# A change to a kernel

A Trainium2 kernel in raw Bass. Each change is traced through the code before it is run; then its result is given, and at the end why.

## The inputs

From the reference program:

~~~python
D_MODEL = 1024
BATCH = 1
SEQ = 512
DEPTH = 2
DEC_BATCH = 8
DEC_SEQ = 1
PAST_LEN = 2048
PAGE_SIZE = 128
N_MIXERS = 2
NSA_HEADS = 16
NSA_KV_HEADS = 4
HEAD_DIM = 64
NSA_GROUP = NSA_HEADS // NSA_KV_HEADS
NSA_Q = NSA_HEADS * HEAD_DIM
NSA_KV = NSA_KV_HEADS * HEAD_DIM
NSA_IN = NSA_Q + 6 * NSA_KV + 3 * NSA_HEADS
BLOCK = 64
TOP_BLOCKS = 16
N_LOCAL_BLOCKS = 2
WINDOW = 512
QUERY_BLOCK = 16
FORCE_SCORE = 1e4
HGRN_HEADS = 8
HGRN_DK = D_MODEL // HGRN_HEADS
HGRN_DV = D_MODEL // HGRN_HEADS
HGRN_CHUNK = 64
N_BUCKETS = 32
MAX_DISTANCE = 1024
D_FF = ((8 * D_MODEL + 3 * 256 - 1) // (3 * 256)) * 256
N_NSA = (DEPTH + 1) // 2
N_HGRN = DEPTH // 2
kernel_name = "nsa_hgrn2_hybrid_step"
_drawn_inputs = setup_inputs
def setup_inputs(seed: int = 0) -> dict:
    key = jax.random.key(seed)
    ks = jax.random.split(key, 24)
    n_pages = PAST_LEN // PAGE_SIZE
    n_used = DEC_BATCH * n_pages
    pool = n_used + (n_used + 3) // 4
    win_buf = min(WINDOW, PAST_LEN)
    nrm = jax.random.normal
    f32 = jnp.float32
    page_table = jax.random.permutation(ks[0], pool)[:n_used].reshape(DEC_BATCH, n_pages).astype(jnp.int32)
    return {
        "x_prompt": nrm(ks[1], (BATCH, SEQ, D_MODEL), f32),
        "x_sample": nrm(ks[2], (DEC_BATCH, DEC_SEQ, D_MODEL), f32),
        "cache_cmp_kv": nrm(ks[3], (N_NSA, pool, PAGE_SIZE, 2, NSA_KV_HEADS, HEAD_DIM), f32),
        "cache_slc_kv": nrm(ks[4], (N_NSA, pool, PAGE_SIZE, 2, NSA_KV_HEADS, HEAD_DIM), f32),
        "state_win_kv": nrm(ks[5], (N_NSA, DEC_BATCH, win_buf, 2, NSA_KV_HEADS, HEAD_DIM), f32),
        "state_hgrn": 0.5 * nrm(ks[6], (N_HGRN, DEC_BATCH, HGRN_HEADS, HGRN_DK, HGRN_DV), f32),
        "page_table": page_table,
        "norm_w": 1.0 + 0.05 * nrm(ks[7], (DEPTH, 4, D_MODEL), f32),
        "nsa_w_in": nrm(ks[8], (N_NSA, D_MODEL, NSA_IN), f32) * D_MODEL ** -0.5,
        "nsa_w_out": nrm(ks[9], (N_NSA, NSA_Q, D_MODEL), f32) * NSA_Q ** -0.5,
        "nsa_cmp_pe": 0.1 * nrm(ks[10], (N_NSA, 2, BLOCK, HEAD_DIM), f32),
        "nsa_cmp_w1": nrm(ks[11], (N_NSA, 2, BLOCK * HEAD_DIM, HEAD_DIM), f32) * (BLOCK * HEAD_DIM) ** -0.5,
        "nsa_cmp_w2": nrm(ks[12], (N_NSA, 2, HEAD_DIM, HEAD_DIM), f32) * HEAD_DIM ** -0.5,
        "rel_bias": 0.5 * nrm(ks[13], (N_BUCKETS, NSA_HEADS), f32),
        "hgrn_w_in": nrm(ks[14], (N_HGRN, D_MODEL, 4 * D_MODEL), f32) * D_MODEL ** -0.5,
        "hgrn_w_out": nrm(ks[15], (N_HGRN, D_MODEL, D_MODEL), f32) * D_MODEL ** -0.5,
        "hgrn_norm_w": 1.0 + 0.05 * nrm(ks[16], (N_HGRN, HGRN_DV), f32),
        "hgrn_lb_logits": nrm(ks[17], (DEPTH, HGRN_HEADS * HGRN_DK), f32),
        "ffn_w_gu": nrm(ks[18], (DEPTH, D_MODEL, 2 * D_FF), f32) * D_MODEL ** -0.5,
        "ffn_w_down": nrm(ks[19], (DEPTH, D_FF, D_MODEL), f32) * D_FF ** -0.5,
    }
def setup_inputs(seed=0):
    import zlib
    import numpy as np
    out = dict(_drawn_inputs(seed))
    spreads = {}
    factors = {}
    for name, (base, spread) in spreads.items():
        noise = np.random.default_rng([zlib.crc32(name.encode()), seed]).standard_normal(out[name].shape)
        drawn = base * np.exp(spread * noise) if base else spread * noise
        out[name] = __import__('jax').numpy.asarray(drawn.astype(out[name].dtype))
    for name, factor in factors.items():
        out[name] = (out[name] * factor).astype(out[name].dtype)
    return out
~~~

## The kernel

This version passes the check below. Parts that the changes do not touch are left out, as marked.

~~~python
import math
from contextlib import ExitStack
import numpy as np
import concourse.bass as bass
from concourse import mybir
F32 = mybir.dt.float32
F32R = mybir.dt.float32r
I32 = mybir.dt.int32
ALU = mybir.AluOpType
ACT = mybir.ActivationFunctionType
AX = mybir.AxisListType.X
P = 128
D_MODEL = 1024
KC = D_MODEL // P
SEQ = 512
NB = 8
T = SEQ + NB
TH = T // 2
# ... lines 19 to 33 left out
HH = 8
NSA_UNITS = 21
HGRN_UNITS = 32
EPS = 1e-6
# ... lines 38 to 43 left out
FINE = (0, 1, 2, 4, 8, 16)
HEAD_TILES = 3
class Seq:
    def __init__(self, eng, sem, base=0):
        self.eng, self.sem, self.base, self.n = eng, sem, base, 0
    def __call__(self, ins):
        ins.then_inc(self.sem, 1)
        self.n += 1
        return self.n
    def wait(self, n=None):
        self.eng.wait_ge(self.sem, self.base + (self.n if n is None else n))
    def link(self, ins):
        self(ins)
        self.wait()
# ... lines 58 to 60 left out
        sb = lambda n, s, d=F32: ctx.enter_context(nc.sbuf_tensor(n, s, d))
        sem = lambda n: ctx.enter_context(nc.semaphore(n))
# ... lines 63 to 66 left out
        self.ident = sb("ident", [P, P])
        self.ones = sb("ones", [P, P])
# ... lines 69 to 73 left out
        self.psum_free = [sem(f"unit_evacuated{s}") for s in range(RING)]
        self.loads = [0] * RING
        self.done = [0] * RING
        self.freed = [1] * RING
def pairs(ap):
    return ap.rearrange("p (h t) -> p h t", h=2)
# ... lines 80 to 101 left out
def linear(c, name, w, n_units, subs, kcs, src, evac, nxt, scale=None, beside=None, norm=None, early=None, late=None, work=None, unrolled=False, first=None, start=0):
    nc = c.nc
    tiles = n_units * subs
    loops, rest = tiles // RING, tiles % RING
    per = 2 if work is not None else RING // subs
    base_load, base_done, base_free = list(c.loads), list(c.done), list(c.freed)
    cut_here = not isinstance(src, tuple)
    with ExitStack() as ctx:
# ... lines 110 to 116 stand in the diff
            xh, xl = [ctx.enter_context(nc.sbuf_tensor(f"{name}_x_{n}", [P, kcs, T], F32R)) for n in ("hi", "lo")]
            x_hi, x_lo = [nc.alloc_semaphore(f"{name}_x_{n}_cut") for n in ("hi", "lo")]
        else:
            xh, xl = src
        post, ssq, y, sq = norm or (None, None, None, None)
        means = (norm is not None) + (post is not None)
        if norm is not None:
            summed, inverse, rooted, scaled, squared, added, own_done = [nc.alloc_semaphore(f"{name}_{n}") for n in
                ("token_sums", "inverse_means", "roots", "scaled", "squares", "squares_added", "chain")]
            x_new = [nc.alloc_semaphore(f"{name}_x_new{j}") for j in range(2)]
        block = ctx.enter_context(nc.Block())
        def rounds(eng, cut, first_done=None, tail=None):
# ... lines 129 to 147 left out
            for s in range(rest):
# ... lines 149 to 168 stand in the diff
        def ready(eng, j, i):
# ... lines 170 to 177 left out
        def _(sp):
# ... lines 179 to 208 left out
        def _(act):
            def cut(i, s):
                act.wait_ge(c.loaded[s], i * 16 + 16 * base_load[s])
                slot_free(act, i, s)
                act.activation(wh[:, s % 2, 0:kcs * P], c.ring[:, s, 0:kcs * P], ACT.Copy).then_inc(c.hi_cut[s], 1)
            def cut_source():
                if post is not None:
                    root(1)
                for k in range(kcs):
# ... lines 218 to 221 left out
                    if norm is not None:
                        if k >= 2:
                            act.wait_ge(added, k - 1)
                        act.activation(sq[:, k % 2, :], src[:, k, :], ACT.Square).then_inc(squared, 1)
            def root(n):
                act.wait_ge(inverse, n)
# ... lines 228 to 234 stand in the diff
                dve.wait_ge(c.loaded[s], i * 16 + 16 * base_load[s])
                slot_free(dve, i, s)
                dve.wait_ge(c.hi_cut[s], i + (base_done[s] + 1))
                dve.tensor_tensor(wl[:, s % 2, 0:kcs * P], c.ring[:, s, 0:kcs * P], wh[:, s % 2, 0:kcs * P].bitcast(F32),
                                  ALU.subtract).then_inc(c.lo_cut[s], 1)
            def cut_source():
# ... lines 241 to 265 left out
            def tail():
                if post is not None:
                    dve.wait_ge(scaled, kcs)
                dve.wait_ge(added, kcs)
                inverse_mean(ps[2])
                dve.wait_ge(rooted, means)
# ... lines 272 to 278 left out
                                             ALU.subtract).then_inc(x_lo, 1)
# ... lines 280 to 286 stand in the diff
                for k in range(1, kcs, 2):
                    pool.wait_ge(scaled, k + 1)
                    pool.tensor_tensor(src[:, k, :], src[:, k, :], y[:, 1, :], ALU.add).then_inc(x_new[1], 1)
                    pool.wait_ge(x_new[1], k // 2 + 1)
            if first is not None:
                first.gpsimd(pool)
            (rounds if work is None else rounds_beside)(pool, None)
        @block.tensor
        def _(pe):
# ... lines 296 to 326 left out
            def add_squares(k):
                pe.wait_ge(squared, k + 1)
                token_sums(ps[2], sq[:, k % 2, :], k == 0, k == kcs - 1).then_inc(added, 1)
# ... lines 330 to 335 left out
            for s in range(max(start, 1), RING):
                if s == 2 and norm is not None:
                    pe.wait_ge(inverse, means)
                one(s, 0)
# ... lines 340 to 345 stand in the diff
                        one(s, i)
# ... lines 347 to 353 left out
def evac_nsa(c, HT):
    def evac(eng, ps, j, i, ready):
        if eng is not c.nc.vector or j is None:
            return
        n = i * RING + j
        ready(eng, j, i)
        eng.tensor_tensor(pairs((c.XW[:, n, :] if n < KC else HT[:, n - KC, :])), ps[j][:, :, 0:TH], pairs(c.rstd[:, :]),
                          ALU.mult).then_inc(c.psum_free[j], 1)
# ... lines 362 to 393 left out
COLS = [slice(h * TH, (h + 1) * TH) for h in range(2)]
class Crossing:
    def __init__(self, c, name, Y, post_w, scale, xs, bank, sq, ssq, by_pool):
        sem = lambda n: c.nc.alloc_semaphore(f"{name}_{n}")
# ... lines 398 to 406 stand in the diff
        pool.wait_ge(self.squared, x + 1)
        pool.wait_ge(self.added, x + 1)
        pool.tensor_tensor(total, total, new, ALU.add).then_inc(self.added, 1)
    def sums(self, pe, h, x):
        pe.wait_ge(self.added, x + 1)
        pe.matmul(self.bank[:, h, 0:TH], self.c.ones[:, :], self.ssq[:, COLS[h]], start=True, stop=True)\
          .then_inc(self.summed, 1)
# ... lines 414 to 417 left out
    def post_mean(self, dve, own, h):
        dve.wait_ge(self.summed, h + 1)
        self.mean(dve, own, h)
    def root(self, act, n, t):
        act.wait_ge(self.inverse, n)
        act.activation(self.c.rstd[:, t], self.c.rstd[:, t], ACT.Sqrt).then_inc(self.rooted, 1)
# ... lines 424 to 437 left out
    def cut(self, act, h, k):
        t = COLS[h]
        act.wait_ge(self.x_new, h * KC + k + 1)
        act.activation(self.xs[0][:, k, t], self.c.X[:, k, t], ACT.Copy, scale=self.scale[:, k:k + 1]).then_inc(self.x_hi, 1)
# ... lines 442 to 446 left out
    def square(self, act, h, k, buffers):
        n = h * KC + k
# ... lines 449 to 454 stand in the diff
        pe.matmul(self.bank[:, h, 0:TH], self.c.ones[:, :], self.sq[:, n % buffers, :], start=k == 0, stop=k == KC - 1)\
          .then_inc(self.x_added, 1)
class Layer:
    PRE = 3
    ROUNDS = 2 * FF // RING
    DOWN = 6 * RING
    def __init__(self, c, name, w, nxt, post_w, scale, hidden, xs, ws, sq, ssq, ps, x_ready=None, out=None):
        nc = c.nc
        sem = lambda n: nc.alloc_semaphore(f"{name}_{n}")
        self.c, self.w, self.nxt, self.hidden, self.xs, self.ps, self.sq, self.x_ready, self.out_y = \
            c, w, nxt, hidden, xs, ps, sq, x_ready, out
        self.ws = ws
        self.loads, self.done, self.freed = list(c.loads), list(c.done), list(c.freed)
# ... lines 468 to 479 left out
        self.end = Crossing(c, f"{name}_end", c.XW, post_w[1], scale[1], xs, ps[3], sq, ssq,
                            [list(range(1, KC)), list(range(1, KC)) if out is None else list(range(1, KC, 2))])
# ... lines 482 to 484 left out
        self.evac = evac_swiglu(c, hidden[0], hidden[1], a_t, g_t, (self.silu, sem("hidden_made"), self.used_h))
# ... lines 486 to 489 left out
        self.base_down = 2 + self.ROUNDS
# ... lines 491 to 499 left out
        evac, ready, ps, done = self.evac, self.ready, self.ps, self.done
# ... lines 501 to 545 left out
    def scalar(self, act):
        c, ps, Y, mid, end = self.c, self.ps, self.c.XW, self.mid, self.end
        def cut(n, slot, at=None, kcs=KC):
            s = n % RING if at is None else at[1]
            if at is None:
                act.wait_ge(c.loaded[s], 16 * (self.loads[s] + 2 + n // RING))
            else:
                act.wait_ge(c.loaded[s], at[0] * 16 + 16 * (self.loads[s] + 2))
            act.activation(self.w_hi[slot][:, 0:kcs * P], c.ring[:, s, 0:kcs * P], ACT.Copy).then_inc(c.hi_cut[s], 1)
# ... lines 555 to 618 left out
        for n in range(self.DOWN + 2):
# ... lines 620 to 631 left out
                down_out(n // 2 - 1, 0)
# ... lines 633 to 644 stand in the diff
            end.root(act, 1, COLS[0])
        if self.nxt is None:
            return
# ... lines 648 to 658 stand in the diff
        own, own_end = Seq(dve, mid.chain), Seq(dve, end.chain)
        def cut(n, slot, at=None, kcs=KC):
            s = n % RING if at is None else at[1]
            if at is None:
                dve.wait_ge(c.hi_cut[s], self.done[s] + 3 + n // RING)
            else:
                dve.wait_ge(c.hi_cut[s], at[0] + (self.done[s] + 3))
            dve.tensor_tensor(self.w_lo[slot][:, 0:kcs * P], c.ring[:, s, 0:kcs * P],
                              self.w_hi[slot][:, 0:kcs * P].bitcast(F32), ALU.subtract).then_inc(c.lo_cut[s], 1)
# ... lines 668 to 705 left out
        dve.wait_ge(mid.x_added, 2 * KC)
        own.link(dve.tensor_scalar(pairs(c.rstd[:, :]), mid.bank[:, :, 0:TH], 1.0 / D_MODEL, EPS, ALU.mult, ALU.add))
        dve.reciprocal(c.rstd[:, :], c.rstd[:, :]).then_inc(mid.inverse, 1)
        dve.wait_ge(mid.rooted, 3)
# ... lines 710 to 715 stand in the diff
            if n == 0:
                self.evac(dve, self.ps, RING - 1, self.ROUNDS - 1, self.ready)
            if n == 17:
                end.post_mean(dve, own_end, 0)
            if n == 18:
                dve.wait_ge(end.rooted, 1)
                dve.wait_ge(self.down_half_out, RING)
                for j in range(RING):
                    dve.wait_ge(c.psum_free[j], self.freed[j] + self.base_down + 1)
            if 18 <= n < 22:
                for k in (2 * n - 36, 2 * n - 35):
                    end.update(dve, own_end, 0, k)
# ... lines 728 to 737 stand in the diff
        if self.nxt is None:
# ... lines 739 to 743 left out
        for k in range(KC):
            end.rest(dve, 1, k)
            if k + 3 < KC:
# ... lines 747 to 753 stand in the diff
            if half is None:
                mid.add(pool, n, pairs(ssq[:, :]), self.mq[n % 2])
# ... lines 756 to 780 left out
        for u in range(RING, 8):
            end.add(pool, u, ssq[:, COLS[0]], self.sq[:, u % 2, :])
        pool.wait_ge(self.down_half_out, RING)
# ... lines 784 to 789 stand in the diff
    def tensor(self, pe):
        c, ps, mid, end, done, freed = self.c, self.ps, self.mid, self.end, self.done, self.freed
# ... lines 792 to 808 left out
        def gate_up(bank, slot, halves=(0, 1), first=None, each=None):
            for k in range(KC):
                if first is not None:
                    pe.wait_ge(first.x_lo, halves[0] * KC + k + 1)
                mm = products(bank, slot, self.xs, k, k, halves, k == 0, k == KC - 1)
                if each is not None:
                    each(k)
            return mm
        def down(n, halves=(0, 1)):
# ... lines 818 to 820 left out
            for k in range(SUBK):
# ... lines 822 to 824 left out
                mm = products(ps[u % RING], n % 2, self.hidden, k, x, halves, sub == 0 and k == 0, sub == 1 and k == SUBK - 1)
# ... lines 826 to 833 stand in the diff
            pe.wait_ge(c.psum_free[n], freed[n])
# ... lines 835 to 884 left out
        if self.nxt is None:
# ... lines 886 to 905 stand in the diff
PAGES_A_CHUNK = 16
# ... lines 907 to 910 left out
class Attention:
    def __init__(self, c, ctx, HT, kcT, vcS, arena):
        nc = c.nc
        sb = lambda n, s: ctx.enter_context(nc.sbuf_tensor(n, s, F32))
# ... lines 915 to 924 left out
        self.gates = sb("sample_gates", [P, 3])
# ... lines 926 to 934 left out
        ps = [ctx.enter_context(nc.psum_tensor(f"row_ps{j}", [P, 512], F32)) for j in range(2)]
        made, moved = [nc.alloc_semaphore(f"row_{n}") for n in ("products", "scaled")]
        oh_in = nc.alloc_semaphore("row_onehot_loaded")
        block = ctx.enter_context(nc.Block())
        @block.sync
        def _(sp):
            sp.dma_start(oh, d["onehot_rows"][:, 0]).then_inc(oh_in, 16)
            sp.dma_start(tabs[:, :], d["tabs"]).then_inc(oh_in, 16)
            for dst, src in loaded[1]:
                sp.dma_start(dst, d[src]).then_inc(loaded[0], 16)
            for s in range(RING):
                load_tile(sp, c, d["nsa_w_in"], s, s, KC)
            sp.wait_ge(loaded[0], 16 * len(loaded[1]))
        @block.scalar
        def _(act):
            act.wait_ge(moved, 2)
            act.dma_start(d["bias_scratch"], R).then_inc(row_out, 16)
        @block.gpsimd
        def _(pool):
            pool.memset(c.ones[:, :], 1.0)
            for s in range(RING):
                pool.sem_inc(c.psum_free[s], 1)
        @block.tensor
        def _(pe):
            pe.wait_ge(oh_in, 32)
            for j in range(2):
                pe.matmul(ps[j][0:16, :], tabs[:, 0:16], oh[:, j * 512:(j + 1) * 512], start=True, stop=True)\
                  .then_inc(made, 1)
        @block.vector
        def _(dve):
            for j in range(2):
                dve.wait_ge(made, j + 1)
                dve.tensor_scalar(R[:, j * 512:(j + 1) * 512], ps[j][0:16, :], HD ** 0.5, None, ALU.mult).then_inc(moved, 1)
# ... lines 968 to 975 left out
        sem = lambda n: nc.alloc_semaphore(f"cmp_{n}")
# ... lines 977 to 995 left out
        second, moved, own_done = sem("second_products"), sem("rep_ready"), sem("chain")
        pairs_ready, cleared, kc_ready = sem("prompt_pairs_ready"), sem("keys_cleared"), sem("keys_diagonal")
        gated, gates_turned, gates_out, gate_saved, gates_in = [sem(n) for n in
            ("gates", "gates_turned", "gates_copied", "sample_gates_saved", "sample_gates_loaded")]
# ... lines 1000 to 1006 left out
        block = ctx.enter_context(nc.Block())
# ... lines 1008 to 1042 left out
        def _(pool):
            for g in range(2, NCH):
                load_chunk(pool, g, 1)
# ... lines 1046 to 1232 left out
    turns = [0, 1, 3, 6]
# ... lines 1234 to 1237 left out
def attention(c, d, at):
# ... lines 1239 to 1246 left out
        sem = lambda n: nc.alloc_semaphore(f"pa_{n}")
        sb = lambda n, s: ctx.enter_context(nc.sbuf_tensor(f"pa_{n}", s, F32))
# ... lines 1249 to 1254 left out
        qz, acc_w, O = carve(free, 0, 512), carve(free, 512, 512), carve(free, 1024, 2, 2 * P)
# ... lines 1256 to 1264 left out
        total = sb("sample_total", [P, 2])
# ... lines 1266 to 1281 left out
        block = ctx.enter_context(nc.Block())
# ... lines 1283 to 1501 left out
        def _(pool):
            pool.wait_ge(at.slot_in[slot_of(0)], loads(0))
            pool.dma_start(at.slots[slot_of(0)][P - 1:P, :, 2 * P:4 * P], at.Vnew[:, 2 * P:4 * P]).then_inc(v_patched, 16)
            for s in range(STEPS):
                pool.wait_ge(scale_ready, s + 1)
                for h in range(2):
                    for k, i, col, w in units(s, h):
                        ins = pool.tensor_scalar(E[h][s % 4][:, col:col + w], E[h][s % 4][:, col:col + w], sc[:, k:k + 1], None,
                                                 ALU.mult)
                    ins.then_inc(weighted[h], 1)
# ... lines 1512 to 1661 left out
            own.wait()
# ... lines 1663 to 1675 stand in the diff
        self.prod = two("decay_products", [P, SEQ])
        self.sig, self.A, self.kt = sb("sigmoid_q", [P, T]), sb("A", [P, SEQ]), sb("ke_tok", [P, SEQ])
# ... lines 1678 to 1682 left out
        self.state = [sb(f"state{j}", [P, NB, P]) for j in range(3)]
        self.vb = two("v_spread", [P, NB, P])
        self.fs, self.ks, self.qs = [sb(n, [P, HH, NB]) for n in ("f_sample", "k_sample", "q_sample")]
        self.lg, self.mx, self.lb, self.om = sb("logits", [P, 2, HH]), sb("max", [P, HH]), sb("lb", [P, HH]), sb("one_minus_lb", [P, HH])
        self.const_in, self.cleared, self.lb_shifted, self.lb_exp, self.chain = [sem(n) for n in
            ("constants", "cleared", "lb_shifted", "lb_exp", "chain")]
        self.f_sig, self.f_made, self.k_made, self.q_sig, self.q_made, self.q_sampled, self.q_first, self.products = [sem(n) for n in
            ("f_sigmoid", "f_made", "k_made", "q_sigmoid", "q_made", "q_sampled", "q_decayed", "decay_products")]
        self.level, self.q_up, self.k_up = sems("level"), sems("q_up"), sems("k_up")
        self.v_turned, self.v_out, self.ke_turned, self.ke_out, self.placed = [sem(n) for n in
            ("v_turned", "v_copied", "ke_turned", "ke_copied", "A_placed")]
        self.near_done, self.state_made, self.state_done, self.out_made, self.out_copied = [sem(n) for n in
            ("near_picked", "state_products", "states", "outputs", "outputs_copied")]
        self.v_saved, self.sampled, self.decayed, self.stepped, self.s_out_made, self.s_out_copied = [sem(n) for n in
            ("v_saved", "v_spread", "state_decayed", "state_stepped", "sample_outputs", "sample_outputs_copied")]
        self.v_in = [sem(f"v_spread{j}_loaded") for j in range(2)]
# ... lines 1699 to 1706 stand in the diff
        b = a.rearrange("p (n two m) -> p n two m", two=2, m=m)
# ... lines 1708 to 1715 left out
    def heads(self, n):
        tile = n - 1
        return tile // HEAD_TILES, tile % HEAD_TILES
    def evac(self, eng, ps, j, i, ready):
        c = self.c
        if eng is not c.nc.vector or j is None:
            return
        n = i * 2 + j
        ready(eng, j, i)
        if n < HEAD_TILES * HH:
            h, kind = n // HEAD_TILES, n % HEAD_TILES
            dst = (self.f, self.q, self.v)[kind][h % 2][:, :]
            if h >= 2 and kind == 0:
                eng.wait_ge(self.k_up[0], h - 1)
            if h >= 2 and kind == 2:
                eng.wait_ge(self.v_saved, 16 * (h - 1))
                eng.wait_ge(self.v_turned, h - 1)
        else:
            dst = self.gate[:, n - HEAD_TILES * HH, :]
        eng.tensor_tensor(pairs(dst), ps[j][:, :, 0:TH], pairs(c.rstd[:, :]), ALU.mult).then_inc(c.psum_free[j], 1)
# ... lines 1736 to 1771 left out
    def scalar(self, act, n):
        c = self.c
        period, phase = self.heads(n)
        hb, hc, hs = period - 1, period - 2, period - 3
# ... lines 1776 to 1778 left out
        if phase == 0:
# ... lines 1780 to 1784 left out
            if 0 <= hc < HH:
# ... lines 1786 to 1807 left out
                act.activation(self.kt[:, :], self.turns, ACT.Copy).then_inc(self.ke_out, 1)
        if phase == 1:
            if period < HH:
# ... lines 1811 to 1817 stand in the diff
                self.evacuated(act, HEAD_TILES * period + 1)
                if period:
                    act.wait_ge(self.q_made, period)
                act.activation(self.sig[:, :], self.q[period % 2][:, :], ACT.Sigmoid).then_inc(self.q_sig, 1)
# ... lines 1822 to 1827 left out
            if 0 <= hc < HH:
                act.wait_ge(self.out_made, hc + 1)
                act.activation(c.XW[:, hc, 0:SEQ], self.O, ACT.Copy).then_inc(self.out_copied, 1)
# ... lines 1831 to 1843 stand in the diff
            self.raise_keys(pool, hb, 1)
# ... lines 1845 to 1907 left out
    def vector(self, dve, n):
        period, phase = self.heads(n)
        hb, hc = period - 1, period - 2
        if n == 1:
# ... lines 1912 to 1917 stand in the diff
            if 0 <= hc < HH:
                self.pick(dve, hc, self.B1, (4, 5))
# ... lines 1920 to 1981 left out
    def near_level(self, pe, h, x, queries):
        bank, K = (self.B0, self.B1)[x // 4], self.K[h % 2]
        for i in range(TILES):
            for b in range(4):
                t = slice(i * P + 32 * b, i * P + 32 * b + 32)
                mm = pe.matmul(bank[32 * b:32 * b + 32, x % 4 * P + 32 * i:x % 4 * P + 32 * i + 32], K[:, t], queries[:, t],
                               start=True, stop=True, skip_group_check=True)
        return mm
# ... lines 1990 to 1996 stand in the diff
        is_b, is_c, is_s = [0 <= h < HH for h in (hb, hc, hs)]
        if at == 0:
# ... lines 1999 to 2011 left out
            if is_c:
                self.risen(pe, hc, 5)
                K, Q = self.K[hc % 2], self.Q[hc % 2]
# ... lines 2015 to 2042 left out
        if at == 3:
            if is_b:
                self.risen(pe, hb, 2)
# ... lines 2046 to 2062 stand in the diff
                self.near_level(pe, hb, 5, self.Q[hb % 2]).then_inc(self.level[4], 1)
            if is_c:
                pe.wait_ge(self.state_done, hc + 1)
# ... lines 2066 to 2074 left out
        if at == 5 and is_b:
            self.risen(pe, hb, 4)
            K, Q = self.K[hb % 2], self.Q[hb % 2]
            for i in range(TILES):
                for b in (0, 2):
                    s = i * P + 32 * b
# ... lines 2081 to 2140 stand in the diff
        c.pages = top.enter_context(nc.sbuf_tensor("pages", [1, NB * PAGES], I32))
        onw = top.enter_context(nc.sbuf_tensor("hgrn_norm_w", [P, 1], F32))
        loaded = top.enter_context(nc.semaphore("setup_loaded"))
        c.x_in = top.enter_context(nc.semaphore("x_reloaded"))
        c.XW = top.enter_context(nc.sbuf_tensor("mixer_out", [P, KC, T], F32))
        def layer(i, ctx, banks, w_mix, nxt, scale, x_ready=None, out=None):
            f32r = lambda n, s: ctx.enter_context(nc.sbuf_tensor(f"layer{i}_{n}", s, F32R))
            ps = [banks.enter_context(nc.psum_tensor(f"layer{i}_ps{j}", [P, 2, 512], F32)) for j in range(RING)]
            xs = [f32r(f"x_{n}", [P, KC, T]) for n in ("hi", "lo")]
            ws = [f32r(f"w_{n}", [P, 2, SUBK * P]) for n in ("hi", "lo")]
            sq = ctx.enter_context(nc.sbuf_tensor(f"layer{i}_squares", [P, 3, TH], F32))
            with ExitStack() as inner:
                hidden = [inner.enter_context(nc.sbuf_tensor(f"layer{i}_h_{n}", [P, FF, T], F32R)) for n in ("hi", "lo")]
                return Layer(c, f"layer{i}", [w_mix, d[f"w_gu{i}"], d[f"w_down{i}"]], nxt, (c.nw[:, i, 1], c.nw[:, i, 3]),
                             scale, hidden, xs, ws, sq, ssq, ps, x_ready, out)
        with ExitStack() as nsa:
            nsa.enter_context(nc.cleanup_on_exit())
            sb = lambda n, s: nsa.enter_context(nc.sbuf_tensor(n, s, F32))
            HT = sb("HT", [P, NSA_UNITS - KC, T])
# ... lines 2160 to 2186 left out
            with nc.sbuf_tensor("nsa_in_sq", [P, 2, T], F32) as sq:
# ... lines 2188 to 2193 left out
        ssq = top.enter_context(nc.sbuf_tensor("squares_summed", [P, T], F32))
        with ExitStack() as hg:
            hg.enter_context(nc.cleanup_on_exit())
            banks = hg.enter_context(ExitStack())
# ... lines 2198 to 2209 stand in the diff
            block = last.enter_context(nc.Block())
            block.sync(stage.sync)
# ... lines 2212 to 2326 left out
~~~

## The check

Each version is built for the chip and then run in the instruction-level simulator with its race detector on. The run must end, and the outputs must be finite and agree with the reference within bounds. A version can fail by a data race, a semaphore race, a deadlock, NaN or inf, wrong values, a read of memory that it has not written, or a refusal by the build. The simulator fills memory that was never written with NaN and refuses most reads of bytes that still belong to an earlier tile. The race detector takes semaphore waits and drains, with what follows from them, as order. Queue order serves between TensorE's matmuls and transposes, except in the row-tile case below; on another engine it does not order a compute instruction's write after an earlier compute instruction's read, whatever the distance. It also counts as data races, when nothing orders them, two engines on one PSUM bank and 32-partition quadrant, reads included; two matmuls from different row tiles of one tiling mode into one bank and quadrant; and two Pool instructions in which different Q7 cores both read or both write the same 16 partitions, the cores being counted from each operand's start partition. A wait on an engine's compute instruction covers its earlier compute instructions. Most reads of SBUF or PSUM bytes last written under another tensor's name are refused, padding included.

## Change 1, to the kernel above

~~~diff
--- before.py
+++ after.py
@@ -110,7 +110,7 @@
         ps = first.ps if first is not None else \
             [ctx.enter_context(nc.psum_tensor(f"{name}_ps{j}", [P, 2, 512], F32)) for j in range(per)]
         if work is not None:
-            work.use_banks([ps[2 + j // 2][:, j % 2, :] for j in range(4)])
+            work.use_banks(ps[2:4])
         wh, wl = first.ws if first is not None else \
             [ctx.enter_context(nc.sbuf_tensor(f"{name}_w_{n}", [P, 2, kcs * P], F32R)) for n in ("hi", "lo")]
         if cut_here:
@@ -149,20 +149,25 @@
                 step(loops, s)
             r, q = (loops, rest - 1) if rest else (loops - 1, RING - 1)
             evac(eng, ps, q // subs, r, ready)
-        def rounds_beside(eng, cut, first_done=None, tail=None):
+        def rounds_beside(eng, cut):
             hook = {nc.scalar: work.scalar, nc.vector: work.vector, nc.gpsimd: work.gpsimd}[eng]
             for n in range(tiles + 2):
-                if cut is not None and start <= n < tiles:
+                if n == 0:
+                    continue
+                if cut is not None and start < n < tiles:
                     cut(n // RING, n % RING)
-                if n == 0:
-                    if first_done is not None:
-                        first_done()
+                if n == 1:
+                    if eng is nc.vector:
+                        first.rooted(eng)
+                    if cut is not None:
+                        cut(0, start)
+                    work.evac(eng, ps, 0, 0, tile_used)
+                    hook(eng, n)
                     continue
-                if n == 1 and tail is not None and norm is not None:
-                    tail()
                 hook(eng, n)
                 if n <= tiles:
                     work.evac(eng, ps, (n - 1) % per, (n - 1) // per, tile_used)
+            hook(eng, tiles + 2)
         def tile_used(eng, j, i):
             n = i * per + j
             eng.wait_ge(c.tile_done[n % RING], n // RING + (base_done[n % RING] + 1))
@@ -228,7 +233,10 @@
                 act.activation(c.rstd[:, :], c.rstd[:, :], ACT.Sqrt).then_inc(rooted, 1)
             if first is not None:
                 first.scalar(act)
-            (rounds if work is None else rounds_beside)(act, cut, cut_source if cut_here else None, lambda: root(means))
+            if work is None:
+                rounds(act, cut, cut_source if cut_here else None, lambda: root(means))
+            else:
+                rounds_beside(act, cut)
         @block.vector
         def _(dve):
             def cut(i, s):
@@ -280,7 +288,10 @@
             own = Seq(dve, own_done) if norm is not None else None
             if first is not None:
                 first.vector(dve)
-            (rounds if work is None else rounds_beside)(dve, cut, cut_source if cut_here else None, tail)
+            if work is None:
+                rounds(dve, cut, cut_source if cut_here else None, tail)
+            else:
+                rounds_beside(dve, cut)
         @block.gpsimd
         def _(pool):
             if post is not None:
@@ -340,6 +351,7 @@
             if work is not None:
                 for n in range(RING, tiles):
                     one(n % RING, n // RING)
+                work.spread_out(pe)
             elif loops > 1:
                 for i in repeat(pe, 1, loops, unrolled):
                     for s in range(RING):
@@ -398,9 +410,9 @@
         self.c, self.Y, self.post_w, self.scale, self.xs = c, Y, post_w, scale, xs
         self.bank, self.sq, self.ssq, self.by_pool = bank, sq, ssq, by_pool
         self.squared, self.added, self.summed, self.inverse, self.rooted, self.y_scaled, self.x_new, self.x_hi, self.x_lo, \
-            self.x_squared, self.x_added, self.chain = [sem(n) for n in
+            self.x_squared, self.x_added, self.pre_summed, self.chain = [sem(n) for n in
             ("mixer_squares", "mixer_squares_added", "token_sums", "inverse_means", "roots", "y_scaled", "x_new", "x_hi_cut",
-             "x_lo_cut", "x_squares", "x_squares_added", "chain")]
+             "x_lo_cut", "x_squares", "x_squares_added", "next_token_sums", "chain")]
     def clear(self, pool):
         pool.memset(self.ssq[:, :], 0.0).then_inc(self.added, 1)
     def add(self, pool, x, total, new):
@@ -449,6 +461,20 @@
         if n >= buffers:
             act.wait_ge(self.x_added, n - buffers + 1)
         act.activation(self.sq[:, n % buffers, :], self.c.X[:, k, COLS[h]], ACT.Square).then_inc(self.x_squared, 1)
+    def gather(self, pool, k):
+        pool.wait_ge(self.x_squared, k + 1)
+        total = self.ssq[:, COLS[0]]
+        if k == 1:
+            pool.wait_ge(self.summed, 1)
+            pool.tensor_tensor(total, self.sq[:, 0, :], self.sq[:, 1, :], ALU.add).then_inc(self.x_added, 2)
+        else:
+            pool.wait_ge(self.x_added, k)
+            pool.tensor_tensor(total, total, self.sq[:, k % 2, :], ALU.add).then_inc(self.x_added, 1)
+    def gathered(self, pe):
+        pe.wait_ge(self.x_added, KC)
+        pe.wait_ge(self.inverse, 1)
+        pe.matmul(self.bank[:, 0, 0:TH], self.c.ones[:, :], self.ssq[:, COLS[0]], start=True, stop=True)\
+          .then_inc(self.pre_summed, 1)
     def add_squares(self, pe, h, k, buffers):
         n = h * KC + k
         pe.wait_ge(self.x_squared, n + 1)
@@ -633,12 +659,15 @@
             self.chores(act, n)
             if n in (18, 20, 22, 24):
                 down_out(n // 2 - 5, 1)
-        end.root(act, 2 if self.nxt is None else 3, COLS[1])
-        if self.nxt is not None:
-            for k in range(KC):
-                end.cut(act, 1, k)
-                end.square(act, 1, k, 2)
-            end.root(act, 4, COLS[1])
+        if self.nxt is None:
+            end.root(act, 2, COLS[1])
+            return
+        end.root(act, 2, COLS[0])
+        end.root(act, 3, COLS[1])
+        for k in range(KC):
+            end.cut(act, 1, k)
+            end.square(act, 1, k, 3)
+        end.root(act, 4, COLS[1])
     def chores(self, act, n):
         end = self.end
         if n == 17:
@@ -648,11 +677,7 @@
         if 19 <= n < 23:
             for k in (2 * n - 38, 2 * n - 37):
                 end.cut(act, 0, k)
-        if 20 <= n < 24:
-            for k in (2 * n - 40, 2 * n - 39):
                 end.square(act, 0, k, 2)
-        if n == 24:
-            end.root(act, 2, COLS[0])
     def vector(self, dve):
         c, mid, end = self.c, self.mid, self.end
         Y = c.XW
@@ -710,6 +735,8 @@
         self.rounds(dve, cut)
         base = (self.base_down - 2) * RING
         for n in range(self.DOWN + 2):
+            if n == self.DOWN + 1 and self.nxt is not None:
+                end.post_mean(dve, own_end, 1)
             if n < self.DOWN or self.nxt is not None:
                 self.down_used(dve, n - 2)
                 cut(base + n, n % 2, kcs=SUBK if n < self.DOWN else KC)
@@ -728,10 +755,11 @@
             if self.nxt is not None and 19 <= n < 23:
                 for k in (2 * n - 38, 2 * n - 37):
                     end.rest(dve, 0, k)
-            if self.nxt is not None and n == 24:
-                dve.wait_ge(end.x_added, KC)
+            if self.nxt is not None and n == self.DOWN:
+                dve.wait_ge(end.pre_summed, 1)
                 end.mean(dve, own_end, 0)
-        end.post_mean(dve, own_end, 1)
+        if self.nxt is None:
+            end.post_mean(dve, own_end, 1)
         dve.wait_ge(end.rooted, 2 if self.nxt is None else 3)
         for j in range(RING):
             dve.wait_ge(c.psum_free[j], self.freed[j] + self.base_down + 2)
@@ -747,7 +775,8 @@
                 end.update(dve, own_end, 1, k + 3)
         dve.wait_ge(end.x_added, 2 * KC)
         end.mean(dve, own_end, 1)
-        dve.wait_ge(end.rooted, 4)
+    def rooted(self, dve):
+        dve.wait_ge(self.end.rooted, 4)
     def gpsimd(self, pool):
         c, mid, end, ssq = self.c, self.mid, self.end, self.mid.ssq
         def mixed(n, half=None):
@@ -784,6 +813,9 @@
         end.pool_times(pool, 0, 1)
         for u in range(RING, 8):
             end.add(pool, u + RING, ssq[:, COLS[1]], self.sq[:, 2, :])
+            if self.nxt is not None and u < 7:
+                for k in {4: (1,), 5: (2, 3), 6: (4, 5, 6, 7)}[u]:
+                    end.gather(pool, k)
         for j in range(RING):
             pool.wait_ge(c.psum_free[j], self.freed[j] + self.base_down + 2)
         end.pool_times(pool, 1, 2 if self.nxt is None else 3)
@@ -826,8 +858,8 @@
                 if n == 4 * RING and k == 3:
                     pe.wait_ge(self.down_half_out, RING)
                     end.sums(pe, 0, 8)
-                if self.nxt is not None and 20 <= n < 24 and k in (4, 9):
-                    end.add_squares(pe, 0, 2 * (n - 20) + (k > 4), 2)
+                if self.nxt is not None and n == self.DOWN - 1 and k == 3:
+                    end.gathered(pe)
             return mm
         for n in range(RING):
             pe.wait_ge(c.lo_cut[n], done[n] + 1)
@@ -886,20 +918,21 @@
             pe.wait_ge(c.psum_free[3], freed[3] + self.base_down + 2)
             end.sums(pe, 1, 12)
             return
+        def second_sums(k):
+            if k == 5:
+                pe.wait_ge(c.psum_free[3], freed[3] + self.base_down + 2)
+                end.sums(pe, 1, 12)
         for n in range(2):
             pe.wait_ge(c.lo_cut[n], done[n] + self.base_down + self.DOWN // RING + 1)
             pe.wait_ge(end.inverse, 1)
-            gate_up(ps[n], n, (0,), first=end)
-            if n == 0:
-                pe.wait_ge(c.psum_free[3], freed[3] + self.base_down + 2)
-                end.sums(pe, 1, 12)
+            gate_up(ps[n], n, (0,), first=end, each=second_sums if n == 0 else None)
         for n in range(2):
             pe.wait_ge(c.psum_free[n], freed[n] + self.base_down + 2)
             pe.wait_ge(end.inverse, 3)
             if n == 0:
-                gate_up(ps[0], 0, (1,), first=end, each=lambda k: end.add_squares(pe, 1, k - 1, 2) if k else None)\
+                gate_up(ps[0], 0, (1,), first=end, each=lambda k: end.add_squares(pe, 1, k - 1, 3) if k else None)\
                     .then_inc(c.tile_done[0], 1)
-                end.add_squares(pe, 1, KC - 1, 2)
+                end.add_squares(pe, 1, KC - 1, 3)
             else:
                 gate_up(ps[n], n, (1,), first=end).then_inc(c.tile_done[n], 1)
         pe.wait_ge(end.inverse, 4)
@@ -1663,13 +1696,13 @@
     for s in range(RING):
         c.loads[s] += 1
 class Recurrence:
-    def __init__(self, c, ctx, d, gate):
+    def __init__(self, c, ctx, d, gate, onw):
         nc = c.nc
         sb = lambda n, s, t=F32: ctx.enter_context(nc.sbuf_tensor(f"rec_{n}", s, t))
         sem = lambda n: nc.alloc_semaphore(f"rec_{n}")
         sems = lambda n: [sem(f"{n}{j}") for j in range(7)]
         two = lambda n, s: [sb(f"{n}{j}", s) for j in range(2)]
-        self.c, self.d, self.gate = c, d, gate
+        self.c, self.d, self.gate, self.onw = c, d, gate, onw
         self.base_free = list(c.freed)
         self.f, self.q, self.v = [two(n, [P, T]) for n in ("f", "q", "v")]
         self.K, self.Q, self.vt = [two(n, [P, SEQ]) for n in ("K", "Q", "v_tok")]
@@ -1699,8 +1732,14 @@
         self.state_in = [sem(f"state{j}_loaded") for j in range(3)]
         self.state_saved = [sem(f"state{j}_saved") for j in range(3)]
         self.final_saved = sem("final_states_saved")
-    def use_banks(self, banks):
-        self.B0, self.B1, self.turns, self.O = banks
+        self.head_of, self.head_to, self.rms = sb("norm_head_of", [P, HH, HH]), sb("norm_head_to", [HH, HH, P]), sb("norm_inverse_rms", [HH, T])
+        self.norm_consts, self.squared, self.squares_in, self.inverse, self.rooted, self.gate_made, self.gated, self.spread_in, \
+            self.normed = [sem(f"norm_{n}") for n in ("constants", "squares", "squares_added", "inverse_means", "roots",
+                                                      "gates", "gated", "spread", "done")]
+        self.sq = [self.sig, self.f[0], self.q[0], self.v[0], self.f[1], self.q[1], self.v[1], self.sig]
+    def use_banks(self, pairs_of_banks):
+        self.near_banks, self.out_banks = pairs_of_banks
+        self.B0, self.B1, self.turns, self.O = [b[:, j, :] for b in pairs_of_banks for j in range(2)]
     def evacuated(self, eng, n):
         eng.wait_ge(self.c.psum_free[n % 2], self.base_free[n % 2] + n // 2 + 1)
     def halves(self, a, m):
@@ -1811,7 +1850,7 @@
                 self.evacuated(act, HEAD_TILES * period)
                 act.activation(self.f[period % 2][:, :], self.f[period % 2][:, :], ACT.Sigmoid).then_inc(self.f_sig, 1)
         if phase == 2:
-            if 0 <= hs < HH:
+            if 0 <= hs < HH - 1:
                 act.wait_ge(self.s_out_made, hs + 1)
                 act.activation(c.XW[:, hs, SEQ:T], self.turns[:, 0:NB], ACT.Copy).then_inc(self.s_out_copied, 1)
             if period < HH:
@@ -1831,13 +1870,73 @@
         g = n - 2 - HEAD_TILES * HH
         if 0 <= g < HH:
             self.evacuated(act, HEAD_TILES * HH + g)
-            act.activation(self.gate[:, g, :], self.gate[:, g, :], ACT.Sigmoid)
+            act.activation(self.gate[:, g, :], self.gate[:, g, :], ACT.Sigmoid).then_inc(self.gate_made, 1)
+        if n == 27:
+            act.wait_ge(self.level[0], HH)
+            act.wait_ge(self.k_up[0], HH)
+            act.wait_ge(self.q_up[0], HH)
+            act.wait_ge(self.v_turned, HH)
+            act.wait_ge(self.v_saved, 16 * (HH - 1))
+            self.squares(act, range(0, 3))
+        if n == 28:
+            self.squares(act, range(3, 6))
+        if n == 30:
+            act.wait_ge(self.v_saved, 16 * HH)
+            self.squares(act, (6,))
+        if n == 31:
+            act.wait_ge(self.s_out_made, HH)
+            act.activation(c.XW[:, HH - 1, SEQ:T], self.turns[:, 0:NB], ACT.Copy).then_inc(self.s_out_copied, 1)
+            act.wait_ge(self.squares_in, 1)
+            self.squares(act, (7,))
+        if n == 32:
+            act.wait_ge(self.inverse, 1)
+            act.activation(self.rms[:, :], self.rms[:, :], ACT.Sqrt).then_inc(self.rooted, 1)
+    def squares(self, act, heads):
+        for h in heads:
+            act.wait_ge(self.out_copied, h + 1)
+            act.wait_ge(self.s_out_copied, h + 1)
+            act.activation(self.sq[h][:, :], self.c.XW[:, h, :], ACT.Square).then_inc(self.squared, 1)
+    def sum_squares(self, pe, heads):
+        for h in heads:
+            pe.wait_ge(self.squared, h + 1)
+            for x in range(2):
+                mm = pe.matmul(self.near_banks[0:HH, x, 0:TH], self.head_of[:, h, :], self.sq[h][:, COLS[x]], start=h == 0,
+                               stop=h == HH - 1, skip_group_check=True)
+            mm.then_inc(self.squares_in, 1)
+    def spread_out(self, pe):
+        pe.wait_ge(self.rooted, 1)
+        for h in range(HH):
+            if h >= 2:
+                pe.wait_ge(self.normed, h - 1)
+            for x in range(2):
+                mm = pe.matmul((self.out_banks, self.near_banks)[h % 2][:, x, 0:TH], self.head_to[:, h, :], self.rms[:, COLS[x]],
+                               start=True, stop=True)
+            mm.then_inc(self.spread_in, 1)
+    def gate_heads(self, dve, heads):
+        for h in heads:
+            y = self.c.XW[:, h, :]
+            dve.wait_ge(self.squared, h + 1)
+            dve.wait_ge(self.gate_made, h + 1)
+            dve.scalar_tensor_tensor(y, y, self.onw[:, 0:1], self.gate[:, h, :], ALU.mult, ALU.mult).then_inc(self.gated, 1)
+    def norm_heads(self, dve, heads):
+        for h in heads:
+            y = self.c.XW[:, h, :]
+            dve.wait_ge(self.gated, h + 1)
+            dve.wait_ge(self.spread_in, h + 1)
+            dve.tensor_tensor(pairs(y), pairs(y), (self.out_banks, self.near_banks)[h % 2][:, :, 0:TH], ALU.mult)\
+               .then_inc(self.normed, 1)
     def gpsimd(self, pool, n):
         period, phase = self.heads(n)
         hb, hc = period - 1, period - 2
         if n == 1:
             pool.memset(self.A[:, :], 0.0).then_inc(self.cleared, 1)
             pool.memset(self.near[:, :, :], 0.0).then_inc(self.cleared, 1)
+        if n == 4:
+            pool.memset(self.head_of[:, :, :], 0.0).then_inc(self.norm_consts, 1)
+            pool.tensor_copy(self.head_to[:, :, :], self.c.ident[0:HH, 0:HH].unsqueeze(2).broadcast_to([HH, HH, P]))\
+                .then_inc(self.norm_consts, 1)
+            pool.wait_ge(self.norm_consts, 2)
+            pool.memset(self.head_of[:, :, :].rearrange("p a b -> p (a b)")[:, 0:HH * HH:HH + 1], 1.0).then_inc(self.norm_consts, 1)
         if phase == 0:
             self.raise_keys(pool, hb, 0)
             self.raise_keys(pool, hc, 6)
@@ -1912,6 +2011,17 @@
             self.own = Seq(dve, self.chain)
             self.lower_bound(dve, self.own)
         own = self.own
+        if n == 32:
+            r = self.rms[:, :]
+            dve.wait_ge(self.squares_in, HH)
+            own.link(dve.tensor_scalar(pairs(r), self.near_banks[0:HH, :, 0:TH], 1.0 / P, EPS, ALU.mult, ALU.add))
+            dve.reciprocal(r, r).then_inc(self.inverse, 1)
+        if 28 <= n <= 33:
+            self.gate_heads(dve, range(0, 2) if n == 28 else (n - 27,))
+        if n == 34:
+            self.norm_heads(dve, range(HH - 1))
+            self.gate_heads(dve, (HH - 1,))
+            self.norm_heads(dve, (HH - 1,))
         if phase == 0:
             self.raise_queries(dve, hb, 0)
             self.raise_queries(dve, hc, 6)
@@ -1990,7 +2100,22 @@
     def risen(self, pe, h, j):
         pe.wait_ge(self.q_up[j], h + 1)
         pe.wait_ge(self.k_up[j], h + 1)
+    def sample_out(self, pe, h):
+        pe.wait_ge(self.stepped, h + 1)
+        pe.wait_ge(self.q_sampled, h + 1)
+        for b in range(NB):
+            mm = pe.matmul(self.turns[:, b:b + 1], self.state[h % 3][:, b, :], self.qs[:, h, b:b + 1], start=True, stop=True)
+        mm.then_inc(self.s_out_made, 1)
     def tensor(self, pe, point):
+        if point == 57:
+            pe.wait_ge(self.norm_consts, 3)
+            pe.wait_ge(self.near_done, HH * len(FINE))
+            pe.wait_ge(self.placed, HH)
+        if point == 60:
+            pe.wait_ge(self.s_out_copied, HH - 1)
+            self.sample_out(pe, HH - 1)
+        if point in (57, 59, 61):
+            self.sum_squares(pe, {57: range(0, 3), 59: range(3, 6), 61: range(6, HH)}[point])
         tile, second = point // 2, point % 2
         period, at = tile // HEAD_TILES, 2 * (tile % HEAD_TILES) + second
         hb, hc, hs = period - 1, period - 2, period - 3
@@ -2046,17 +2171,9 @@
                 if hb:
                     pe.wait_ge(self.placed, hb)
                 self.near_level(pe, hb, 4, self.Q[hb % 2]).then_inc(self.level[3], 1)
-            if is_s:
-                pe.wait_ge(self.stepped, hs + 1)
-                pe.wait_ge(self.q_sampled, hs + 1)
-                if is_c:
-                    pe.wait_ge(self.state_done, hc + 1)
-                else:
-                    pe.wait_ge(self.s_out_copied, hs)
-                for b in range(NB):
-                    mm = pe.matmul(self.turns[:, b:b + 1], self.state[hs % 3][:, b, :], self.qs[:, hs, b:b + 1],
-                                   start=True, stop=True)
-                mm.then_inc(self.s_out_made, 1)
+            if is_s and is_c:
+                pe.wait_ge(self.state_done, hc + 1)
+                self.sample_out(pe, hs)
         if at == 4:
             if is_b:
                 self.risen(pe, hb, 3)
@@ -2081,60 +2198,6 @@
                     mm = pe.matmul(self.B1[32 * b:32 * b + 32, 256 + 32 * i:288 + 32 * i], K[:, s:s + 32],
                                    Q[:, s + 32:s + 64], start=True, stop=True, skip_group_check=True)
             mm.then_inc(self.level[5], 1)
-def hgrn_norm(c, gate, sq, onw):
-    nc = c.nc
-    with ExitStack() as ctx:
-        sem = lambda n: nc.alloc_semaphore(f"hn_{n}")
-        sb = lambda n, s: ctx.enter_context(nc.sbuf_tensor(f"hn_{n}", s, F32))
-        pick = sb("pick", [P, HH, HH])
-        spread = sb("spread", [HH, HH, P])
-        r = sb("inverse_rms", [HH, T])
-        ps = ctx.enter_context(nc.psum_tensor("hn_ps", [HH, 2, 512], F32))
-        ps_b = [ctx.enter_context(nc.psum_tensor(f"hn_spread{j}", [P, 2, 512], F32)) for j in range(2)]
-        squared, summed, mean_in, rooted, own_done, spread_in, gated, normed, consts = [sem(n) for n in
-            ("squares", "sums", "means", "roots", "chain", "spread_in", "gated", "normed", "consts")]
-        block = ctx.enter_context(nc.Block())
-        @block.tensor
-        def _(pe):
-            pe.wait_ge(consts, 3)
-            for h in range(HH):
-                pe.wait_ge(squared, h + 1)
-                for x in range(2):
-                    mm = pe.matmul(ps[:, x, 0:TH], pick[:, h, :], sq[:, h, x * TH:(x + 1) * TH], start=h == 0,
-                                   stop=h == HH - 1, skip_group_check=True)
-            mm.then_inc(summed, 1)
-            pe.wait_ge(rooted, 1)
-            for h in range(HH):
-                if h >= 2:
-                    pe.wait_ge(normed, h - 1)
-                for x in range(2):
-                    mm = pe.matmul(ps_b[h % 2][:, x, 0:TH], spread[:, h, :], r[:, x * TH:(x + 1) * TH], start=True, stop=True)
-                mm.then_inc(spread_in, 1)
-        @block.scalar
-        def _(act):
-            for h in range(HH):
-                act.activation(sq[:, h, :], c.XW[:, h, :], ACT.Square).then_inc(squared, 1)
-            act.wait_ge(mean_in, 1)
-            act.activation(r[:, :], r[:, :], ACT.Sqrt).then_inc(rooted, 1)
-        @block.vector
-        def _(dve):
-            own = Seq(dve, own_done)
-            dve.memset(pick[:, :, :], 0.0).then_inc(consts, 1)
-            dve.tensor_copy(spread[:, :, :], c.ident[0:HH, 0:HH].unsqueeze(2).broadcast_to([HH, HH, P])).then_inc(consts, 1)
-            dve.wait_ge(consts, 2)
-            dve.memset(pick[:, :, :].rearrange("p a b -> p (a b)")[:, 0:HH * HH:HH + 1], 1.0).then_inc(consts, 1)
-            for h in range(HH):
-                dve.wait_ge(squared, h + 1)
-                dve.scalar_tensor_tensor(c.XW[:, h, :], c.XW[:, h, :], onw[:, 0:1], gate[:, h, :], ALU.mult, ALU.mult)\
-                   .then_inc(gated, 1)
-            dve.wait_ge(summed, 1)
-            own.link(dve.tensor_scalar(pairs(r[:, :]), ps[:, :, 0:TH], 1.0 / P, EPS, ALU.mult, ALU.add))
-            dve.reciprocal(r[:, :], r[:, :]).then_inc(mean_in, 1)
-            for h in range(HH):
-                dve.wait_ge(gated, h + 1)
-                dve.wait_ge(spread_in, h + 1)
-                dve.tensor_tensor(pairs(c.XW[:, h, :]), pairs(c.XW[:, h, :]), ps_b[h % 2][:, :, 0:TH], ALU.mult)\
-                   .then_inc(normed, 1)
 def program(nc, d):
     with ExitStack() as top:
         c = Core(nc, top)
@@ -2198,12 +2261,10 @@
             stage = layer(0, hg, banks, d["nsa_w_out"], d["hgrn_w_in"], (c.nw[:, 0, 2], c.nw[:, 1, 0]), x_ready=c.x_in)
             gate = hg.enter_context(nc.sbuf_tensor("hgrn_gate", [P, HH, T], F32))
             with ExitStack() as shared:
-                rec = Recurrence(c, shared, d, gate)
+                rec = Recurrence(c, shared, d, gate, onw)
                 linear(c, "hgrn_in", d["hgrn_w_in"], HGRN_UNITS, 1, KC, tuple(stage.xs), rec.evac, (d["hgrn_w_out"], KC),
                        early=rec.constants, work=rec, first=stage, start=2)
             banks.close()
-            with nc.sbuf_tensor("hgrn_squares", [P, HH, T], F32) as squares:
-                hgrn_norm(c, gate, squares, onw)
         with ExitStack() as last:
             last.enter_context(nc.cleanup_on_exit())
             stage = layer(1, last, last, d["hgrn_w_out"], None, (c.nw[:, 1, 2], None), out=d["y"])
~~~

### Trace

1. Hunks in order.
 - `linear`: `use_banks(ps[2:4])`; `rounds_beside` skips n=0, calls `first.rooted(eng)` at n=1 on Vector, cuts tile `start` there, and adds `hook(eng, tiles + 2)`. Scalar and Vector choose between `rounds` and `rounds_beside`. Tensor calls `work.spread_out(pe)` after the last tile.
 - `Crossing`: semaphore `pre_summed`; new `gather` (Pool sums squares into `ssq` columns 0, incrementing `x_added`) and `gathered` (one matmul into `bank` half 0).
 - `Layer.scalar`: roots 2 and 3 after the loop, second-half squares in 3 buffers. `chores`: squares of half 0 move to n=19..22, and root 2 leaves.
 - `Layer.vector`: `post_mean(…,1)` at n=25, `mean(…,0)` at n=24 after `pre_summed`; `rooted` split off.
 - `Layer.gpsimd`: gathers {4: (1,), 5: (2,3), 6: (4,5,6,7)} between the `end.add` calls.
 - `Layer.tensor`: per-tile `add_squares` replaced by `gathered` at n=DOWN-1, k=3; `second_sums` at k=5; 3 buffers.
 - `Recurrence`: norm constants, `rms`, nine semaphores, `self.sq` aliases of sig/f/q/v; squares at n=27..31; gating and norm on Vector; sums at points 57, 59, 61; `sample_out`. `hgrn_norm` is removed.

2. `rounds_beside`. `start=2`, tiles=32, so n runs 1..33 and then 34. At n=1 Vector waits `rooted` 4 of layer 0, then cuts slot 1 and slot 2. The old code cut tile 2 at n=2 and skipped 0 and 1 there. Now the condition `start < n` begins at 3, and `cut(0, start)` covers tile 2 once. No tile is cut twice. The moved wait still precedes `work.evac(eng, ps, 0, 0, …)`, the first reader of `c.rstd`. This closes.

3. Inverse and root counts. DOWN = 24. Vector gives inverse 1 at n=17, 2 at n=24 (`end.mean(…,0)`), 3 at n=25 (`post_mean(…,1)`). Scalar's roots 2 and 3 follow in that order after its loop. The numbering holds, provided that each engine gets there.

4. `x_added` values. Gather 1 adds 2, and each later gather adds 1, so gather k leaves the count at k+1, and gather 7 gives 8. Tensor's `add_squares(1, …)` needs `x_squared` 9, which Scalar raises after root 3, hence after inverse 3, after `pre_summed`, after `x_added` 8. No increment from Tensor mixes with Pool's, so no semaphore race.

5. Buffers at the start of half 0. `square` for n=0 and 1 has no wait. Slots 0 and 1 last held mixer squares for `end.add(pool, u, …, self.sq[:, u % 2, :])`, u=4..7. The cut of k=0 before it waits `x_new`, which follows root 1, inverse 1, `summed` 1, and `sums(pe, 0, 8)` waits `added` 9, after all those adds. Ordered.

6. Can Scalar and Pool wait on each other in the new interleaving? Scalar's per-tile order is printed: `self.chores(act, n)`, then `if n in (18, 20, 22, 24): down_out(n//2 - 5, 1)`. That gives units 4, 5, 6, 7 of half 1 at n = 18, 20, 22, 24. Pool's order is `end.add(pool, u + RING, …)`, whose wait is `self.squared, x + 1`, so u=4 needs squared 9, u=5 needs 10, u=6 needs 11, u=7 needs 12; then come the gathers.
 - n=18: `down_out(4,1)` supplies squared 9. Pool adds and stands at gather 1.
 - n=19: `chores` squares k=0, 1, without waits. x_squared=2. Gather 1 runs, x_added=2.
 - n=20: k=2 waits x_added ≥ 1, k=3 waits ≥ 2; both pass. x_squared=4. Then `down_out(5,1)`: squared 10. Pool adds u=5 and runs gathers 2 and 3, x_added=4.
 - n=21: k=4 waits ≥ 3, k=5 waits ≥ 4; both pass. x_squared=6. There is no `down_out` at this n.
 - n=22: `chores` comes first. k=6 has `n >= buffers`, wait `n - buffers + 1` = 5. x_added is 4; only gather 4 makes it 5.
 Pool reaches gather 4 only under u=6, behind `end.add(pool, 10, …)`, which waits squared ≥ 11. The eleventh mixer square is that of unit 6, half 1.

7. Who supplies squared 11? The body of `down_out` is left out. Its placement still decides much: unit 6 of half 1 is evacuated at Scalar's n=22, after `chores(22)`. Could Vector or Pool square it instead? Vector's printed loop at n=18..22 holds updates and rests, with no square for that unit, and Pool's printed tail holds no square either. The read slot `self.sq[:, 2, :]` is a single buffer, refilled per unit, so unit 6's square cannot have been made earlier with unit 5's either. Half-0 squares cannot inflate the count: x=0..3 are whole units, x=4..7 are half 0, x=8..11 are half 1, matching `sums` waits of added 9 and 13. So Scalar waits for Pool's gather 4, and Pool waits for Scalar's `down_out(6,1)`, which stands later in Scalar's own stream. Nothing else increments `x_added` here: Tensor's old `add_squares(pe, 0, …)` at 20 ≤ n < 24, which used to break such a dependence, has been removed. The cycle closes on every schedule.

8. Does it occur in this program? Layer 0 has `nxt = d["hgrn_w_in"]`, so `self.nxt is not None` and both the gathers and the early squares are live. Layer 1 returns before them.

9. Remaining places, briefly. `gathered` sits in Tensor's n=23 tile and waits x_added 8, so it starves as well. `self.near_banks` at point 57 is entered after `near_done` and `placed`, both full, and the squares take f/q/v after `level[0]`, `k_up[0]`, `q_up[0]`, `v_turned` and `v_saved`. `self.sq[7]` reuses `sig` behind `squares_in` 1. Vector at n=32 waits `squares_in` 8, fed by point 61 and Scalar's n=31, without a cycle. Head 7's sample output goes to point 60, after `s_out_copied` 7. `spread_out` waits `rooted`, so near_banks has already been read by the mean. The `head_of` and `head_to` constants are Pool writes in SBUF, with a wait on `norm_consts` 2 between writes. No earlier-met fault shows there.

10. Weighing. The norm move looks sound where it is printed. The certain fault is in layer 0's end crossing: the table places gathers 4 and 5 behind the add of unit 6, whereas Scalar needs gather 4 before it can produce that unit's square. The forecast is a deadlock during the down projection at n=22. The one reservation is the hidden body of `down_out`.

Verdict before the run: it deadlocks (chance of passing: 5 in 100).

### Result

The version deadlocked.

~~~text
DeadlockException: Deadlock detected!
simulate(): machine quiescent with 33 timeline(s) still parked — deadlock:
  core 0 I-10283: parked on SemWait { wait: SyncWait { sync_type: semaphore, id: 111, ant_name: Some("rest_cut3"), wait_mode: sem_ge_imm, wait_value: Some(24), wait_reg: None }, receive_overhead_ns: 0 }
  core 0 I-10778: parked on SemWait { wait: SyncWait { sync_type: semaphore, id: 155, ant_name: Some("layer0_end_x_squares_added"), wait_mode: sem_ge_imm, wait_value: Some(5), wait_reg: None }, receive_overhead_ns: 8 }
  core 0 I-11536: parked on SemWait { wait: SyncWait { sync_type: semaphore, id: 152, ant_name: Some("layer0_end_x_hi_cut"), wait_mode: sem_ge_imm, wait_value: Some(8), wait_reg: None }, receive_overhead_ns: 7 }
  core 0 I-12634: parked on SemWait { wait: SyncWait { sync_type: semaphore, id: 145, ant_name: Some("layer0_end_mixer_squares"), wait_mode: sem_ge_imm, wait_value: Some(11), wait_reg: None }, receive_overhead_ns: 8 }
  core 0 I-15080: parked on SemWait { wait: SyncWait { sync_type: semaphore, id: 111, ant_name: Some("rest_cut3"), wait_mode: sem_ge_imm, wait_value: Some(24), wait_reg: None }, receive_overhead_ns: 29 }
[cut]
~~~

## Trying a fix

Steps 6 and 7 found this fault. I-10778, on `layer0_end_x_squares_added` 5, is the wait of `square` for k=6 at n=22; I-12634, on `layer0_end_mixer_squares` 11, is Pool's `end.add` for u=6, ahead of gather 4. The message is cut. Gathers 4 and 5 belong under u=5.

~~~diff
--- before.py
+++ after.py
@@ -815,5 +815,5 @@
             end.add(pool, u + RING, ssq[:, COLS[1]], self.sq[:, 2, :])
             if self.nxt is not None and u < 7:
-                for k in {4: (1,), 5: (2, 3), 6: (4, 5, 6, 7)}[u]:
+                for k in {4: (1,), 5: (2, 3, 4, 5), 6: (6, 7)}[u]:
                     end.gather(pool, k)
         for j in range(RING):
~~~

Gathers 4 and 5 need `x_squared` 5 and 6, which Scalar gives at n=21, so `x_added` stands at 6 before k=6 and k=7 wait for 5 and 6 at n=22. Unit 6 then supplies mixer square 11, and gathers 6 and 7 follow its add. Every gather still runs once and in order, so counts and buffers hold. The main risk is a fault hidden until now in the norm moved beside the recurrence, where much code is left out. Chance of passing: 77 in 100.

The patched version passed the check.

The run confirms that the hang is gone and that the norm move behind it passes; it was not run on a chip. The patch cures the fault: Pool keeps all the gathers, in the same order. It gives up only that unit 6's add could come ahead of gathers 4 and 5. Calling `down_out(6, 1)` ahead of `self.chores(act, n)` at n=22 would likely break the cycle too, though its body is left out.

## Why change 1 failed

The rule that decides: a producer may not wait for a buffer whose release stands, in the consumer's program order, behind a wait on something the producer makes later. It comes from the code's waits. Before the change Tensor's `end.add_squares(pe, 0, ...)` raised `x_added` at 20 ≤ n < 24, free of Pool's mixer adds of half 1. The debugging page of the Trainium skill lists unsatisfiable semaphore waits as a cause of hangs, so a chip would hang too (not run).

The trace in hindsight. Step 6 decided it, by running `x_added` to 4 against the wait for 5, and step 7 closed the cycle.

Step 2 is false in "then cuts slot 1 and slot 2": with `start` 2 the test `start < n` fails at n=1, so only `cut(0, start)` runs, on slot 2. Step 8 is inexact in "Layer 1 returns before them": that holds for Scalar's squares in `chores`, while Pool does not return there but skips the gathers by the test `self.nxt is not None`.

Step 7 rested on the left-out body of `down_out`; the parked wait for the mixer squares fits its reading. The pass of the patched version supports step 9's finding of no further fault in the norm move, as far as the check sees.

To carry over. When one engine's accumulations are interleaved between waits on another engine, tabulate for each trip the buffer-reuse count the producer needs and check that it is reached before the waiting engine stands on a later product of that same producer.
